# Splitting the opening projection into high-part and low-part matmul passes, with the third weight chunk's low part moved behind the last activation low half

A Trainium2 kernel in raw Bass, reviewed for correctness before it was run.

## The reference

~~~python
import jax, jax.numpy as jnp
from jax import lax
import numpy as np
D_MODEL = 1024
BATCH = 1
SEQ = 1024
DEPTH = 1
CHUNK = 64
MIX_WIDTH = D_MODEL
CONV_WIDTH = MIX_WIDTH // 2
CONV_KERNEL = 31
HGRN_WIDTH = MIX_WIDTH - CONV_WIDTH
HGRN_HEAD_DIM = 128
HGRN_HEADS = HGRN_WIDTH // HGRN_HEAD_DIM
IN_WIDTH = 2 * CONV_WIDTH + 4 * HGRN_WIDTH
D_FF = -(-8 * D_MODEL // (3 * 256)) * 256
N_MOD = 6
EPS = 1e-6
kernel_name = "hymba_conformer_hgrn2_adaln_block"
def rms_norm(x, g):
    xf = x.astype(jnp.float32)
    y = xf * lax.rsqrt(jnp.mean(xf * xf, axis=-1, keepdims=True) + EPS)
    return (y * g.astype(jnp.float32)).astype(x.dtype)
def layer_norm(x, g, b):
    xf = x.astype(jnp.float32)
    mu = jnp.mean(xf, axis=-1, keepdims=True)
    var = jnp.mean(jnp.square(xf - mu), axis=-1, keepdims=True)
    y = (xf - mu) * lax.rsqrt(var + EPS)
    return (y * g.astype(jnp.float32) + b.astype(jnp.float32)).astype(x.dtype)
def conformer_conv(val, gate, w, b, ln_g, ln_b):
    u = val * jax.nn.sigmoid(gate)
    y = lax.conv_general_dilated(
        u, w[:, None, :].astype(u.dtype), window_strides=(1,),
        padding=[(CONV_KERNEL - 1, 0)],
        dimension_numbers=('NWC', 'WIO', 'NWC'),
        feature_group_count=u.shape[-1]) + b.astype(u.dtype)
    return jax.nn.silu(layer_norm(y, ln_g, ln_b))
def hgrn2(q_raw, f_raw, i_raw, g_raw, lb, norm_g):
    B, S, _ = q_raw.shape
    n_chunks = S // CHUNK
    f32 = jnp.float32
    q = jax.nn.silu(q_raw.astype(f32))
    z = f_raw.astype(f32)
    lb = lb.astype(f32)
    log_f = jnp.logaddexp(jnp.log(lb), jnp.log1p(-lb) + jax.nn.log_sigmoid(z))
    k = (1.0 - lb) * jax.nn.sigmoid(-z)
    v = i_raw.astype(f32)
    def to_chunks(t):
        return t.reshape(B, n_chunks, CHUNK, HGRN_HEADS, HGRN_HEAD_DIM).transpose(1, 0, 3, 2, 4)
    qc, kc, vc = to_chunks(q), to_chunks(k), to_chunks(v)
    bc = jnp.cumsum(to_chunks(log_f), axis=3)
    mask = jnp.tril(jnp.ones((CHUNK, CHUNK), dtype=bool))[:, :, None]
    def step(state, inp):
        q_, k_, v_, b_ = inp
        rel = jnp.where(mask, b_[:, :, :, None, :] - b_[:, :, None, :, :], -jnp.inf)
        scores = jnp.einsum('bhtsk,bhsk->bhts', jnp.exp(rel) * q_[:, :, :, None, :], k_)
        o = (jnp.einsum('bhts,bhsv->bhtv', scores, v_)
             + jnp.einsum('bhtk,bhkv->bhtv', q_ * jnp.exp(b_), state))
        b_end = b_[:, :, -1:, :]
        state = (jnp.exp(b_end[:, :, 0, :])[..., None] * state
                 + jnp.einsum('bhsk,bhsv->bhkv', k_ * jnp.exp(b_end - b_), v_))
        return state, o
    s0 = jnp.zeros((B, HGRN_HEADS, HGRN_HEAD_DIM, HGRN_HEAD_DIM), f32)
    _, o = lax.scan(step, s0, (qc, kc, vc, bc))
    o = o.transpose(1, 0, 3, 2, 4).reshape(B, S, HGRN_HEADS, HGRN_HEAD_DIM)
    o = rms_norm(o, norm_g).reshape(B, S, HGRN_WIDTH)
    return (o * jax.nn.silu(g_raw.astype(f32))).astype(q_raw.dtype)
def setup_inputs(seed: int = 0) -> dict:
    key = jax.random.key(seed)
    ks = jax.random.split(key, 20)
    nrm = lambda k, shape, s: jax.random.normal(k, shape, jnp.float32) * s
    gain = lambda k, shape: 1.0 + nrm(k, shape, 0.05)
    return {
        "x": nrm(ks[0], (BATCH, SEQ, D_MODEL), 1.0),
        "c": nrm(ks[1], (BATCH, D_MODEL), 1.0),
        "w_ada": nrm(ks[2], (DEPTH, D_MODEL, N_MOD * D_MODEL), D_MODEL ** -0.5),
        "b_ada": nrm(ks[3], (DEPTH, N_MOD * D_MODEL), 0.02),
        "g_pre_mix": gain(ks[4], (DEPTH, D_MODEL)),
        "g_post_mix": gain(ks[5], (DEPTH, D_MODEL)),
        "w_in": nrm(ks[6], (DEPTH, D_MODEL, IN_WIDTH), D_MODEL ** -0.5),
        "conv_w": nrm(ks[7], (DEPTH, CONV_KERNEL, CONV_WIDTH), CONV_KERNEL ** -0.5),
        "conv_b": nrm(ks[8], (DEPTH, CONV_WIDTH), 0.02),
        "conv_ln_g": gain(ks[9], (DEPTH, CONV_WIDTH)),
        "conv_ln_b": nrm(ks[10], (DEPTH, CONV_WIDTH), 0.02),
        "hgrn_lower_bounds": nrm(ks[11], (DEPTH, HGRN_WIDTH), 0.1),
        "hgrn_norm_g": gain(ks[12], (DEPTH, HGRN_HEAD_DIM)),
        "w_out": nrm(ks[13], (DEPTH, MIX_WIDTH, D_MODEL), MIX_WIDTH ** -0.5),
        "g_pre_ffn": gain(ks[14], (DEPTH, D_MODEL)),
        "g_post_ffn": gain(ks[15], (DEPTH, D_MODEL)),
        "w_ffn_in": nrm(ks[16], (DEPTH, D_MODEL, 2 * D_FF), D_MODEL ** -0.5),
        "w_ffn_out": nrm(ks[17], (DEPTH, D_FF, D_MODEL), D_FF ** -0.5),
    }
def reference(x, c, w_ada, b_ada, g_pre_mix, g_post_mix, w_in, conv_w, conv_b,
              conv_ln_g, conv_ln_b, hgrn_lower_bounds, hgrn_norm_g, w_out,
              g_pre_ffn, g_post_ffn, w_ffn_in, w_ffn_out):
    lb_all = jnp.cumsum(jax.nn.softmax(hgrn_lower_bounds.astype(jnp.float32), axis=0), axis=0)
    lb_all = lb_all - lb_all[0:1]
    cond = jax.nn.silu(c)
    splits = [CONV_WIDTH, 2 * CONV_WIDTH,
              2 * CONV_WIDTH + HGRN_WIDTH,
              2 * CONV_WIDTH + 2 * HGRN_WIDTH,
              2 * CONV_WIDTH + 3 * HGRN_WIDTH]
    for l in range(DEPTH):
        mod = cond @ w_ada[l] + b_ada[l]
        sh1, sc1, gt1, sh2, sc2, gt2 = [m[:, None, :] for m in jnp.split(mod, N_MOD, axis=-1)]
        h = rms_norm(x, g_pre_mix[l]) * (1.0 + sc1) + sh1
        zin = h @ w_in[l]
        cv_val, cv_gate, q, f, i, og = jnp.split(zin, splits, axis=-1)
        out_a = conformer_conv(cv_val, cv_gate, conv_w[l], conv_b[l], conv_ln_g[l], conv_ln_b[l])
        out_b = hgrn2(q, f, i, og, lb_all[l], hgrn_norm_g[l])
        mix = jnp.concatenate([out_a, out_b], axis=-1) @ w_out[l]
        x = x + gt1 * rms_norm(mix, g_post_mix[l])
        h2 = rms_norm(x, g_pre_ffn[l]) * (1.0 + sc2) + sh2
        gate, up = jnp.split(h2 @ w_ffn_in[l], 2, axis=-1)
        y = (jax.nn.silu(gate) * up) @ w_ffn_out[l]
        x = x + gt2 * rms_norm(y, g_post_ffn[l])
    return x
_drawn_inputs = setup_inputs
def setup_inputs(seed=0):
    import zlib
    import numpy as np
    out = dict(_drawn_inputs(seed))
    spreads = {}
    factors = {'conv_b': 6.503, 'conv_ln_g': 2.985, 'conv_ln_b': 8.0, 'hgrn_norm_g': 3.073}
    for name, (base, spread) in spreads.items():
        noise = np.random.default_rng([zlib.crc32(name.encode()), seed]).standard_normal(out[name].shape)
        drawn = base * np.exp(spread * noise) if base else spread * noise
        out[name] = __import__('jax').numpy.asarray(drawn.astype(out[name].dtype))
    for name, factor in factors.items():
        out[name] = (out[name] * factor).astype(out[name].dtype)
    return out
~~~

## The kernel before

This version passed the check below.

Parts that the change does not touch are left out, as marked.

~~~python
from contextlib import ExitStack
import concourse.bass as bass
from concourse import mybir
F32 = mybir.dt.float32
F32R = mybir.dt.float32r
BF16 = mybir.dt.bfloat16
I32 = mybir.dt.int32
ALU = mybir.AluOpType
ACT = mybir.ActivationFunctionType
AX_X = mybir.AxisListType.X
ds = bass.ds
P = 128
D = 1024
S = 1024
KT = D // P
TT = S // P
HALF = 512
HALF_COLUMNS = (slice(0, HALF), slice(HALF, 2 * HALF))
QUARTERS = [slice(n * HALF // 2, (n + 1) * HALF // 2) for n in range(4)]
CHUNK = 64
TAPS = 31
HEADS = 4
CT = 4
FFT = 22
FB = FFT // 2
D_FF = FFT * P
EPS = 1e-6
HALVES = [1, 2, 4, 8, 16, 32, 64]
RAW = 2
WS = 3
N_IN = 6 * 4
N_OUT = KT
ROW_C, ROW_BADA, ROW_GPRE1, ROWS_FIRST, ROW_GPOST1, ROW_GPRE2, ROW_GPOST2 = 0, 8, 56, 64, 64, 72, 80
ROW_CB, ROW_LNG, ROW_LNB, ROW_LB, ROW_NG, ROWS = 88, 92, 96, 100, 104, 105
CONV_KINDS = (("gate", 4), ("val", 0), ("i", 16), ("f", 12), ("q", 8))
CHUNKS = [(kind, t, base + t) for t in range(4) for kind, base in CONV_KINDS] + [("og", t, 20 + t) for t in range(4)]
SLOTS = ["VT", "VT", "DIAG", "DIAG"] + ["S"] * 7 + ["KDT", "KDT", "C", "C", "O", "O", "OT", "OT"]
ACT_SLOTS = ("VT", "KDT", "O", "OT")
PLACES = [1, 1, 4, 4, 7, 10, 13, 16, 19, 22, 25, 28, 28, 30, 30, 33, 34, 39, 39]
PLACES_LAST = [0, 0, 3, 3, 5, 7, 9, 11, 13, 15, 17, 19, 19, 21, 21, 24, 25, 30, 31]
KEYS_FOR = {2: 4, 4: 5, 5: 6, 6: 7, 7: 8, 8: 9, 9: 10}
VT_LAST, S_FIRST, KDT_LAST, C_LAST, O_LAST, OT_LAST = 1, 4, 12, 14, 16, 18
U_AT = 16
OUT_HIGH = 5
ADA_RING = 2
ADA_ROWS = 3 * KT
ADA_LATE = 4
SHIFT_TILES = 5
EARLY = 3
GROUPS = ([(kt, half) for half in range(2) for kt in range(EARLY)]
          + [(kt, half) for kt in range(EARLY, KT) for half in range(2)])
LATE_TAPS = range(27, 31)
LATE_SUMS = 2 * (len(LATE_TAPS) - 1)
TAP_STEPS = 2 * (TAPS - len(LATE_TAPS))
TAPS_FIRST = [42, 35, 35, 42]
TAPS_EARLY = 11
VEC_LOADS = 9
LAST = [4, 5, 6, 7, 0, 1, 2, 3]
F0 = N_IN + N_OUT
PLAIN = [("G", 0), ("U", 0), ("G", 1), ("U", 1)]
ITEMS = ["a0", "s2", "a1", "s1", "s3", "s4", "b1"]
STEPS = len(ITEMS)
LOADED = ["a0", "b0", "b1", "a1"]
E0 = 2
PAIRS = FB - 1
N_STEPS = 2 * STEPS * PAIRS
A11, S3, A22, A12, S1, S4, S2 = range(7)
OPERAND = [A11, A12, S3, S4, S1, A22, S2]
PRODUCT_OF = [OPERAND.index(n) for n in range(7)]
TILES = 4
DOWN_PLACE = [8, 9, 10, 8, 9, 10, 11]
DOWN_SUM, DOWN_EXTRA = 11, 12
GU_HIGH, DOWN_HIGH = [13, 14, 15], [16, 17]
# ... lines 74 to 84 left out
WEIGHT_PLACES = weight_places()
END_PLACES = [WEIGHT_PLACES[FFT][k] for k in LOADED]
END_HIGH = [8, 9, WEIGHT_PLACES[FFT - 1]["s1"], 10]
# ... lines 88 to 116 left out
A_HEAD = slot_count(ACT_SLOTS, len(SLOTS))
D_HEAD = len(SLOTS) - A_HEAD
def build(nc, t_in, out):
# ... lines 120 to 126 left out
    gg_d = nc.dram_tensor("gg_rows", (2, D), F32).ap()
    ctx = ExitStack()
    with ctx:
        def sem(name):
            return ctx.enter_context(nc.semaphore(name))
        def group(specs):
            made = []
            with ExitStack() as place:
                for name, shape, dt in specs:
                    made.append(place.enter_context(nc.sbuf_tensor(name, shape, dt)))
            return made
        def keep(name, shape, dt=F32):
            return ctx.enter_context(nc.sbuf_tensor(name, shape, dt))
# ... lines 140 to 193 left out
        pair = [ctx.enter_context(nc.psum_tensor(f"pair{i}", [P, S], F32)) for i in range(4)]
# ... lines 195 to 335 left out
        OUT_K = [4, 5, 6, 0, 1, 2, 3, 7]
# ... lines 337 to 388 left out
        def apart(eng, *waits):
            for s_, n in waits:
                eng.wait_ge(s_, n)
            eng.sem_inc(passed, 1)
        block = ctx.enter_context(nc.Block())
        @block.sync
        def _(sp):
# ... lines 396 to 448 left out
            load_chunk(WS + 1)
            sp.wait_ge(h_ready, 16)
            for n in range(ADA_RING):
                load_ada(n)
# ... lines 453 to 559 left out
        def _(pool):
# ... lines 561 to 577 left out
            def mask_late():
                me.done(pool.memset(masks_late[:, :, :], 1.0))
                me.wait()
                for n, half in enumerate(HALVES):
# ... lines 582 to 586 left out
                    me.done(pool.affine_select(out=m, in_=m, compare_op=ALU.is_ge, fill=0.0, base=2 * half - 1,
                                               pattern=[[2 * half, blocks], [0, half]], channel_multiplier=-1))
            def split(j, loads, free, to=None, after_ring=False):
                apart(pool, (raw_loaded[j % RAW], loads), *([(w_used, free)] if free is not None else []),
                      *([(ring_free, 1)] if after_ring else []))
# ... lines 592 to 594 left out
                me.wait()
                pool.tensor_tensor(lo, src, hi, ALU.subtract).then_inc(w_split, 1)
            def low(g):
                pool.wait_ge(hi_done, g - WS + 1)
# ... lines 599 to 634 left out
            for q in range(2):
                pool.wait_ge(first_raw_loaded[2 * 2 + q], 16)
                pool.tensor_copy(w_hi[:, 2, HALF_COLUMNS[q]], first_raw[:, 2, HALF_COLUMNS[q]]).then_inc(third_high, 1)
            low(WS)
            pool.wait_ge(h_ready, 16)
            me.wait()
            pool.memset(pmat[:, :, :], 0.0).then_inc(p_clear, 1)
# ... lines 642 to 654 left out
            def split_plain(g):
# ... lines 656 to 662 left out
                me.wait()
                pool.tensor_tensor(w_lo[:, g % WS, :], src, w_hi[:, g % WS, :], ALU.subtract).then_inc(w_split, 1)
            def weight_full(e, k):
                return place_full(WEIGHT_PLACES[e][k])
# ... lines 667 to 782 left out
        def _(act):
# ... lines 784 to 802 left out
            def hi_parts(call, full, groups):
                for g in groups:
                    kt, half = turn_group(g)
                    if g % 2:
                        act.wait_ge(turned, 16 * call + g + 1)
                        if g > 1:
                            act.wait_ge(h_ready, 16 * call + g - 1)
                        act.activation(full(g), bank(4 * call + g % 4), ACT.Identity, scale=gs[:, call, kt:kt + 1],
                                       bias=mod[:, 24 * call + kt:24 * call + kt + 1]).then_inc(full_act, 1)
                    act.wait_ge(*modulated(call, g))
                    dst = (ha_hi if kt < 4 else hb_hi)[:, kt % 4, half * HALF:(half + 1) * HALF]
                    act.activation(dst, full(g), ACT.Copy).then_inc(hi_ready, 1)
            def squares(tiles):
                for i in tiles:
                    act.wait_ge(x_loaded[i], 16)
                    root_mean_square(x0[:, i, :], w_hi[:, 2, :], i, 0, D).then_inc(ss_ready, 1)
            def full_and_high(g):
                kt, half = GROUPS[g]
# ... lines 821 to 825 left out
                dst = (ha_hi if kt < 4 else hb_hi)[:, kt % 4, half * HALF:(half + 1) * HALF]
                act.activation(turns_of(dst), first_tile(kt, half), ACT.Copy).then_inc(hi_ready, 1)
            squares(range(4))
            act.wait_ge(first_raw_loaded[2], 16)
            act.activation(w_hi[:, 1, HALF_COLUMNS[0]], first_raw[:, 1, HALF_COLUMNS[0]], ACT.Copy).then_inc(first_high, 1)
            full_and_high(0)
            full_and_high(1)
            squares(range(4, TT))
            for g in range(2, 16):
                full_and_high(g)
            act.wait_ge(vec_ready, 2)
            act.activation(lb_tmp[:, 1, :], lb_tmp[:, 0, :], ACT.Exp).then_inc(cond_ready, 1)
            act.preload_act_table_set("sigmoid_and_others")
            def high(g):
                act.wait_ge(raw_loaded[g % RAW], raw_count(g))
                act.wait_ge(w_used, g - WS + 1)
                act.activation(w_hi[:, g % WS, :], raw[:, g % RAW, :], ACT.Copy).then_inc(hi_done, 1)
            def evacuate(g):
                kind, t, _ = CHUNKS[g]
# ... lines 845 to 852 left out
                elif g == 2:
                    act.activation(vt[:, :], pair[3][:, :], ACT.Copy).then_inc(chunk_evac, 1)
                elif kind == "i":
                    act.wait_ge(*slot_done(t - 1, VT_LAST))
# ... lines 857 to 931 left out
            def first_taps(t):
                act.wait_ge(u_evac, t + 1)
                if t:
                    act.wait_ge(y_evac, t)
                act.activation(pair[2][:, :], u[:, 0:S], ACT.Copy, scale=tap_weight(0, t)).then_inc(tap_first, 1)
            def late_products(t, some):
                for n in some:
# ... lines 939 to 947 left out
            def ln_step(piece):
# ... lines 949 to 956 left out
                if piece == 28:
                    act.wait_ge(ln_pe, 2)
                    act.activation(pair[2][:, :], pair[2][:, :], ACT.Ln, scale=1.0 / (CT * P), bias=EPS).then_inc(ln_act, 1)
                    act.wait_ge(ln_act, CT + 1)
                    act.activation(pair[2][:, :], pair[2][:, :], ACT.Exp, scale=-0.5).then_inc(ln_act, 1)
                    act.preload_act_table_set("silu_and_others")
            act.wait_ge(h_ready, 16)
            evacuate(0)
            high(WS)
            act.wait_ge(vec_ready, 3)
            for period in range(5):
                for piece in range(0 if period else 16, 40 if period < 4 else 32):
# ... lines 969 to 994 left out
            def mix_high(n, src):
                kt = OUT_K[n]
                act.activation((ha_hi if kt < 4 else hb_hi)[:, kt % 4, :], src, ACT.Copy).then_inc(mix_hi, 1)
            evacuate(N_IN - 1)
            swish(0)
# ... lines 1000 to 1090 left out
            def operands_behind(e, s):
# ... lines 1092 to 1102 left out
                if s == first + 1:
                    operand_high(bk, S2, s3_raw, (op_sum, 4 * bk + 3))
            act.wait_ge(h_ready, 32)
            silu_gate(0)
            act.wait_ge(x1_stored, 16 * TT)
# ... lines 1108 to 1139 left out
            act.wait_ge(*of_sum(FFT - 1, 6))
            act.activation(pair[1][:, :], w_hi_f[:, 0, :], ACT.Copy).then_inc(gg_copied, 1)
            for n, i in enumerate(LAST):
                act.wait_ge(end_added, n + 1)
                tail_norm(yt[:, i, :], pair[0][:, :], i)
        @block.vector
        def _(dve):
            me = Tally(dve, dve_self)
            dve.wait_ge(vec_turned, 1)
            dve.tensor_copy(vec[:, 0:ROWS_FIRST], bank(7)[:, 0:ROWS_FIRST]).then_inc(vec_ready, 1)
            dve.wait_ge(vec_ready, 1)
            me.done(dve.tensor_scalar(scale_bias[:, :], vec[:, ROW_BADA + KT:ROW_BADA + 2 * KT], 1.0, None, ALU.add))
            def other_vectors():
# ... lines 1153 to 1156 left out
                lbv = vec[:, ROW_LB:ROW_LB + HEADS]
                dve.tensor_tensor(lb_tmp[:, 0, :], lbv, lbv, ALU.subtract).then_inc(vec_ready, 1)
            def lower_bounds():
                dve.wait_ge(cond_ready, 2)
# ... lines 1161 to 1165 left out
                me.wait()
                dve.tensor_scalar(one_less_lb[:, :], lb_tmp[:, 2, :], -1.0, 1.0, ALU.mult, ALU.add).then_inc(vec_ready, 1)
            def normalise(dst, src, col, which):
                me.done(dve.reciprocal(rs[:, which, col:col + 1], rs[:, which, col:col + 1]))
# ... lines 1170 to 1189 left out
            def low_half(g):
                kt, half = GROUPS[g]
                dve.wait_ge(hi_ready, g + 1)
                cols = slice(half * HALF, (half + 1) * HALF)
                hi, lo = (ha_hi, ha_lo) if kt < 4 else (hb_hi, hb_lo)
                dve.tensor_tensor(turns_of(lo[:, kt % 4, cols]), first_tile(kt, half), turns_of(hi[:, kt % 4, cols]),
                                  ALU.subtract).then_inc(h_ready, 1)
            def first_low_part():
                dve.wait_ge(first_high, 1)
                cols = HALF_COLUMNS[0]
                dve.tensor_tensor(w_lo[:, 1, cols], first_raw[:, 1, cols], w_hi[:, 1, cols], ALU.subtract
                                  ).then_inc(first_low, 1)
            def third_low_part(q):
                dve.wait_ge(third_high, q + 1)
                cols = HALF_COLUMNS[q]
                i_ = dve.tensor_tensor(w_lo[:, 2, cols], first_raw[:, 2, cols], w_hi[:, 2, cols], ALU.subtract)
                if q:
                    i_.then_inc(w_split, 1)
            def normalise_x(i):
                dve.wait_ge(ss_ready, i + 1)
                normalise(x0[:, i, :], x0[:, i, :], i, 0).then_inc(xs_ready, 1)
            dve.wait_ge(consts_ready, 2)
            dve.wait_ge(cond_ready, 1)
            scale(0)
            shift(0)
            scale_shift(0)
            for i in range(4):
                normalise_x(i)
            first_low_part()
            scale(1)
            low_half(0)
            shift(1)
            scale_shift(1)
            scale(2)
            low_half(1)
            normalise_x(4)
            shift(2)
            scale_shift(2)
            for i in range(5, TT):
                normalise_x(i)
            low_half(2)
            scale(3)
            low_half(3)
            shift(3)
            scale_shift(3)
            low_half(4)
            scale(4)
            low_half(5)
            shift(4)
            scale_shift(4)
            other_vectors()
            for kt in range(3, KT):
                if kt == KT - 1:
                    third_low_part(0)
                low_half(2 * kt)
                if kt + 2 < KT:
                    scale(kt + 2)
                if kt == KT - 1:
                    third_low_part(1)
                low_half(2 * kt + 1)
                if kt + 2 < KT:
                    shift(kt + 2)
                    scale_shift(kt + 2)
            dve.memset(u[:, 0:TAPS - 1], 0.0)
            lower_bounds()
            def modulate(call, full, groups):
                def lo(g):
                    kt, half = turn_group(g)
                    dve.wait_ge(hi_ready, 16 * call + g + 1)
                    cols = slice(half * HALF, (half + 1) * HALF)
                    hi = (ha_hi if kt < 4 else hb_hi)[:, kt % 4, cols]
                    dve.tensor_tensor((ha_lo if kt < 4 else hb_lo)[:, kt % 4, cols], full(g), hi,
                                      ALU.subtract).then_inc(h_ready, 1)
                for g in groups:
                    kt, half = turn_group(g)
                    if g % 2 == 0:
                        dve.wait_ge(turned, 16 * call + g + 1)
                        if g >= 2:
                            dve.wait_ge(h_ready, 16 * call + g - 1)
                        dve.tensor_scalar(full(g), bank(4 * call + g % 4), gs[:, call, kt:kt + 1],
                                          mod[:, 24 * call + kt:24 * call + kt + 1], ALU.mult, ALU.add
                                          ).then_inc(full_ready, 1)
                    if g > groups[0]:
                        lo(g - 1)
                lo(groups[-1])
            def gated(t):
                dve.wait_ge(*chunk_freed(5 * t))
                dve.wait_ge(w_used, 5 * t + 2)
                if t:
                    dve.wait_ge(tap_done, TAP_STEPS * t)
                val = pair[(5 * t + 1) % 2]
                dve.tensor_tensor(u[:, TAPS - 1:TAPS - 1 + HALF], sg[:, 0:HALF], val[:, 0:HALF], ALU.mult)
                dve.tensor_tensor(backwards(u[:, :], TAPS - 1 + HALF), sg[:, HALF:S].rearrange("p (i n) -> p i n", n=P),
                                  val[:, HALF:S].rearrange("p (i n) -> p i n", n=P), ALU.mult).then_inc(u_evac, 1)
            def tap(n):
                t, m = divmod(n, TAP_STEPS)
                j, h = divmod(m, 2)
                dst = bank(4 + h)
                if j == 0:
                    dve.wait_ge(tap_first, t + 1)
                else:
                    dve.wait_ge(tap_done, n - 1)
                if m < TAP_STEPS - 2:
                    i_ = dve.scalar_tensor_tensor(out=dst, in0=tap_of(j + 1, h), scalar=tap_weight(j + 1, t), in1=dst,
                                                  op0=ALU.mult, op1=ALU.add)
                else:
                    dve.wait_ge(late_added, LATE_SUMS * (t + 1))
                    i_ = dve.tensor_tensor(dst, dst, late_taps[:, h * HALF:(h + 1) * HALF], ALU.add)
                i_.then_inc(tap_done, 1)
# ... lines 1299 to 1329 left out
            def place(t, n, half):
                for late, which in enumerate((masks, masks_late)):
                    m = which[:, HALVES.index(half), :].rearrange("s (b c) -> s b c", c=half)
                    m = m.bitcast(I32).unsqueeze(1).to_broadcast([P, 4, P // (2 * half), half])
# ... lines 1334 to 1386 left out
            def centre(t):
                dve.scalar_tensor_tensor(out=y4[:, t, :], in0=pair[2][:, :], scalar=-1.0 / (CT * P), in1=y4[:, t, :],
                                         op0=ALU.mult, op1=ALU.add).then_inc(ln_dve, 1)
            def add_square(t):
# ... lines 1391 to 1406 left out
            def split_head(n):
                kt = OUT_K[n]
                dve.wait_ge(hb_free, 1)
                dve.wait_ge(mix_ready, n + 1)
                me.done(dve.tensor_copy(hb_hi[:, kt % 4, :], ot[:, n, :]))
                me.wait()
                dve.tensor_tensor(hb_lo[:, kt % 4, :], ot[:, n, :], hb_hi[:, kt % 4, :], ALU.subtract).then_inc(mix_lo, 1)
            for period in range(5):
                if period == 1:
# ... lines 1416 to 1437 left out
            def mix_low(n, src):
                kt = OUT_K[n]
                hi, lo = (ha_hi, ha_lo) if kt < 4 else (hb_hi, hb_lo)
                dve.wait_ge(mix_hi, n - 2)
                dve.tensor_tensor(lo[:, kt % 4, :], src, hi[:, kt % 4, :], ALU.subtract).then_inc(mix_lo, 1)
            dve.wait_ge(ln_act, CT + 2)
            for t in range(CT):
                dve.tensor_tensor(y4[:, t, :], y4[:, t, :], pair[2][:, :], ALU.mult).then_inc(ln_dve, 1)
            dve.wait_ge(act_slots, HEADS * A_HEAD)
            dve.wait_ge(*chunk_freed(N_IN - 1))
# ... lines 1448 to 1522 left out
            def difference(dst, a, b):
                dve.tensor_tensor(dst, a, b, ALU.subtract).then_inc(t_full, 1)
            def token_low(count, lo, full, hi):
                dve.wait_ge(t_high, count)
                dve.tensor_tensor(lo, full, hi, ALU.subtract).then_inc(t_ready, 1)
            def gu_op(e, n, dst, in0, in1, op):
                dve.tensor_tensor(dst, in0, in1, op).then_inc(gu_sum, 1)
# ... lines 1530 to 1572 left out
            def operands_behind(e, s):
# ... lines 1574 to 1592 left out
                if s == 2:
                    operand_low(bk, S4, u1)
            dve.wait_ge(h_ready, 32)
            difference(quarter_sum(3), quarter_sum(0), early_full[:, 0, :, :])
            difference(quarter_sum(0), quarter_sum(1), quarter_sum(0))
# ... lines 1598 to 1637 left out
            def end_add(n):
                i = LAST[n]
                dve.wait_ge(end_made, n + 1)
                dve.wait_ge(combined, 2 * (n % TILES + 1))
                dve.tensor_tensor(yt[:, i, :], yt[:, i, :], pair[2 + n % 2][:, :], ALU.add).then_inc(end_added, 1)
            def fused(n):
                i = LAST[n]
                dve.wait_ge(end_added, n + 1)
                me.done(dve.tensor_tensor(pair[2 + n % 2][:, :], yt[:, i, :], pair[1][:, :], ALU.mult))
            def fused_end(n, parts):
                i = LAST[n]
                dve.wait_ge(tail_ss, TT + n + 1)
                me.done(dve.reciprocal(rs[:, 1, i:i + 1], rs[:, 1, i:i + 1]))
                me.wait()
                dve.wait_ge(x1_back[i // 2], 16)
                for cols in parts:
                    dve.scalar_tensor_tensor(out=x1[:, i, cols], in0=pair[2 + n % 2][:, cols], scalar=rs[:, 1, i:i + 1],
                                             in1=x1[:, i, cols], op0=ALU.mult, op1=ALU.add).then_inc(last_done, 1)
            for n in range(TT):
                end_add(n)
                if n == 1:
                    dve.wait_ge(gg_copied, 1)
                if 0 < n < TT - 1:
                    if n >= 3:
                        dve.wait_ge(tail_done, TT + n - 2)
                    scaled_product(LAST[n - 1], yt[:, LAST[n - 1], :], last_tmp[:, (n - 1) % 2, :], TT + n, pair[1])
                if n == TT - 2:
                    fused(n)
            fused_end(TT - 2, [slice(0, D)])
            fused(TT - 1)
            fused_end(TT - 1, [slice(0, HALF), slice(HALF, D)])
        @block.tensor
        def _(pe):
            pe.wait_ge(consts_ready, 2)
            pe.wait_ge(first_loaded, 48)
            pe.transpose(bank(7)[:, 0:ROWS_FIRST], rows_a[0:ROWS_FIRST, :], ident[0:ROWS_FIRST, 0:ROWS_FIRST]
                         ).then_inc(vec_turned, 1)
            def turn_tiles(call, src, groups):
                for g in groups:
                    kt, half = turn_group(g)
                    if g >= 4:
                        pe.wait_ge(*modulated(call, g - 4))
                    for i in range(4):
                        tile = 4 * half + i
                        pe.wait_ge(xs_ready, TT * call + tile + 1)
                        i_ = pe.transpose(bank(4 * call + g % 4)[:, i * P:(i + 1) * P],
                                          src[:, tile % src.shape[1], kt * P:(kt + 1) * P], ident[:, :])
                    i_.then_inc(turned, 1)
            def turn_x(g):
                kt, half = GROUPS[g]
                if g >= 3:
                    pe.wait_ge(full0_ready, g - 2)
                for i in range(4):
                    pe.wait_ge(xs_ready, 4 * half + i + 1)
                    i_ = pe.transpose(group_bank(g)[:, i * P:(i + 1) * P], x0[:, 4 * half + i, kt * P:(kt + 1) * P],
                                      ident[:, :])
                i_.then_inc(turned, 1)
            def project_group(g):
                kt, half = GROUPS[g]
                cols = slice(half * HALF, (half + 1) * HALF)
                w = slice(kt * P, (kt + 1) * P)
                hi, lo = (ha_hi, ha_lo) if kt < 4 else (hb_hi, hb_lo)
                pe.wait_ge(h_ready, g + 1)
                for n in range(2):
                    if kt == 0:
                        pe.wait_ge(first_low if n else first_split, 1)
                    if kt == 4:
                        pe.wait_ge(w_split, n + 1)
                    for s_, (a, b) in enumerate([(w_hi, hi), (w_hi, lo), (w_lo, hi)]):
                        i_ = pe.matmul(pair[n][:, cols], a[:, n, w], b[:, kt % 4, cols], start=kt == 0 and s_ == 0,
                                       stop=kt == KT - 1 and s_ == 2)
                    if g == 2 * KT - 1:
                        i_.then_inc(w_used, 1)
            for g in range(3):
                turn_x(g)
            pe.wait_ge(vec_loaded, 16 * VEC_LOADS)
            pe.wait_ge(vec_ready, 1)
            pe.transpose(bank(3)[:, 0:ROWS], rows_a[:, :], ident[0:ROWS, 0:ROWS])
            pe.transpose(bank(3)[:, P:P + TAPS * CT], rows_b[:, :], ident[0:TAPS * CT, 0:TAPS * CT]).then_inc(vec_turned, 1)
            project_group(0)
            project_group(1)
            for g in range(3, 6):
                turn_x(g)
            for g in range(2, 16):
                if g == 3:
                    pe.wait_ge(vec_ready, 2)
                project_group(g)
                if 6 <= g + 3 < 16:
                    turn_x(g + 3)
            def split_product(dst, slot, w_cols, x_hi, x_lo, first, last):
                wh, wl = w_hi[:, slot, w_cols], w_lo[:, slot, w_cols]
                steps = [(wh, x_hi), (wh, x_lo), (wl, x_hi)]
                for s_, (w, x) in enumerate(steps):
                    for half in range(2):
                        cols = slice(half * HALF, (half + 1) * HALF)
                        i_ = pe.matmul(dst[:, cols], w, x[:, cols], start=first and s_ == 0, stop=last and s_ == 2)
                return i_
            def project(dst, slot):
                for kt in range(KT):
                    hi, lo = (ha_hi, ha_lo) if kt < 4 else (hb_hi, hb_lo)
                    i_ = split_product(dst, slot, slice(kt * P, (kt + 1) * P), hi[:, kt % 4, :], lo[:, kt % 4, :],
                                       kt == 0, kt == KT - 1)
                return i_
            def project_first():
                pe.wait_ge(w_split, WS)
                for kt in range(KT):
                    hi, lo = (ha_hi, ha_lo) if kt < 4 else (hb_hi, hb_lo)
                    i_ = split_product(pair[3], 2, slice(kt * P, (kt + 1) * P), hi[:, kt % 4, :], lo[:, kt % 4, :],
                                       kt == 0, kt == KT - 1)
                i_.then_inc(w_used, 1)
            def pe_slot(t, n):
                half = [m for m in range(len(SLOTS)) if SLOTS[m] == SLOTS[n]].index(n)
                dst = slot_bank(t, n)
                turns = range(4 * half, 4 * half + 4)
                if len(SLOTS) * t + n >= 2:
                    pe.wait_ge(*(bank_freed(t, n - 2) if n >= 2 else bank_freed(t - 1, n + len(SLOTS) - 2)))
                kind = SLOTS[n]
                cols = lambda i: slice(i * P, (i + 1) * P)
                if kind == "VT":
                    pe.wait_ge(*chunk_freed(5 * t + 2))
                    for i in turns:
                        i_ = pe.transpose(dst[:, cols(i % 4)], vt[:, cols(i)], ident[:, :])
                elif kind == "DIAG":
                    pe.wait_ge(fk_ready, 2 * t + 2)
                    pe.wait_ge(*chunk_freed(5 * t + 4))
                    for i in turns:
                        i_ = pe.matmul(dst[:, cols(i % 4)], qk[:, 1, cols(i)], qk[:, 0, cols(i)], start=True, stop=True)
                elif kind == "S":
                    pe.wait_ge(level, 8 * t + half + 1)
                    pe.wait_ge(keys_ready, 7 * t + half + 1)
                    for i in range(4):
                        i_ = pe.matmul(dst[:, cols(i)], keys[:, half % 2, cols(i)], right_queries(i, 1 << half),
                                       start=True, stop=True)
                elif kind == "KDT":
                    pe.wait_ge(keys_done, 7 * t + 7)
                    for i in turns:
                        i_ = pe.transpose(dst[:, cols(i % 4)], qk[:, 1, cols(i)], ident[:, :])
                elif kind == "C":
                    pe.wait_ge(*bank_freed(t, KDT_LAST))
                    for i in turns[:3] if half else turns:
                        i_ = pe.matmul(dst[:, cols(i % 4)], kdt[:, i, :], v[:, i, :], start=True, stop=True)
                elif kind == "O":
                    pe.wait_ge(*bank_freed(t, C_LAST if half else C_LAST - 1))
                    for i in turns:
                        o = dst[:, cols(i % 4)]
                        i_ = pe.matmul(o, pmat[:, i, :], v[:, i, :], start=True, stop=i == 0, skip_group_check=True)
                        if i:
                            i_ = pe.matmul(o, qk[:, 0, cols(i)], state[:, i, :], start=False, stop=True,
                                           skip_group_check=True)
                else:
                    pe.wait_ge(*bank_freed(t, O_LAST if half else O_LAST - 1))
                    for i in turns:
                        i_ = pe.transpose(dst[:, cols(i % 4)], on[:, i, :], ident[:, :])
                i_.then_inc(pe_slots, 1)
            def channel_sums(dst, src):
                for half in range(2):
                    cols = slice(half * HALF, (half + 1) * HALF)
                    i_ = pe.matmul(dst[:, cols], ones[:, :], src[:, cols], start=True, stop=True)
                i_.then_inc(ln_pe, 1)
            def ln_step(piece):
                if piece == 16:
                    pe.wait_ge(ln_added, CT - 1)
                    channel_sums(pair[2], ln_sum_[:, :])
                if piece == 26:
                    pe.wait_ge(ln_added, 2 * (CT - 1))
                    pe.wait_ge(ln_dve, CT)
                    channel_sums(pair[2], ln_sum_sq[:, :])
            for period in range(5):
                for piece in range(0 if period else 16, 40 if period < 4 else 32):
# ... lines 1807 to 1816 left out
                    if g == N_IN - 1:
                        kt = (kt + 4) % KT
                    hi, lo = (ha_hi, ha_lo) if kt < 4 else (hb_hi, hb_lo)
                    i_ = split_product(pair[g % 2], g % WS, slice(kt * P, (kt + 1) * P), hi[:, kt % 4, :],
                                       lo[:, kt % 4, :], n == 0, n == KT - 1)
                    if n == KT - 1:
                        i_.then_inc(w_used, 1)
# ... lines 1824 to 1829 left out
            def token_product(dst, x_hi, x_lo, wh, wl, first, last):
                for s_, (x, w) in enumerate([(x_hi, wh), (x_hi, wl), (x_lo, wh)]):
                    for half in range(2):
                        cols = slice(half * HALF, (half + 1) * HALF)
                        i_ = pe.matmul(dst[:, cols], x, w[:, cols], start=first and s_ == 0, stop=last and s_ == 2)
                return i_
            def out_tile(i, steps):
                tokens = slice(i * P, (i + 1) * P)
                for n in steps:
                    if i == (2 if n < WS else 0):
                        pe.wait_ge(w_split, N_IN + n + 1)
                        pe.wait_ge(mix_lo, n + 1)
                    kt = OUT_K[n]
                    hi, lo = (ha_hi, ha_lo) if kt < 4 else (hb_hi, hb_lo)
                    g = N_IN + n
                    wh, wl = ((w_hi[:, g % WS, :], w_lo[:, g % WS, :]) if n < WS else
                              (wo_hi[:, n - WS, :], wo_lo[:, n - WS, :]))
                    i_ = token_product(out_pair(i), hi[:, kt % 4, tokens], lo[:, kt % 4, tokens], wh, wl,
                                       n == 0, n == N_OUT - 1)
                return i_
# ... lines 1850 to 1870 left out
            for i in (TT - 2, TT - 1):
                out_tile(i, range(WS, N_OUT)).then_inc(w_used, 1)
            pe.wait_ge(h_ready, 16 + 8)
            def project_part(dst, slot, kt, half):
                cols = slice(half * HALF, (half + 1) * HALF)
                hi, lo = (ha_hi, ha_lo) if kt < 4 else (hb_hi, hb_lo)
                w = slice(kt * P, (kt + 1) * P)
                wh, wl = w_hi[:, slot, w], w_lo[:, slot, w]
                for s_, (a, x) in enumerate([(wh, hi), (wh, lo), (wl, hi)]):
                    i_ = pe.matmul(dst[:, cols], a, x[:, kt % 4, cols], start=kt == 0 and s_ == 0,
                                   stop=kt == KT - 1 and s_ == 2)
                return i_
            def gate_up(e):
# ... lines 1884 to 1887 left out
            def gu_product(e, s):
# ... lines 1889 to 1909 left out
                for n in range(4):
                    w = slice(n * P, (n + 1) * P)
                    for s_, (a, x) in enumerate([(wh, x_hi), (wh, x_lo), (wl, x_hi)]):
                        i_ = pe.matmul(dst, a[:, w], x[:, n, :], start=s in (0, 1, 3, 4) and n == 0 and s_ == 0,
                                       stop=n == 3 and s_ == 2, skip_group_check=True)
                i_.then_inc(gu_done, 1)
            def down_tile(k):
# ... lines 1917 to 1924 left out
                if k >= TILES:
                    pe.wait_ge(down_read, k - TILES + 1)
                tokens = slice(t * P, (t + 1) * P)
                hi, lo = op_hi[:, OPERAND[q], tokens], op_lo[:, OPERAND[q], tokens]
                wh, wl = place_part(DOWN_HIGH[d % 2]), place_part(DOWN_PLACE[q])
                for s_, (x, w) in enumerate([(hi, wh), (hi, wl), (lo, wh)]):
                    i_ = pe.matmul(bank(4 + t), x, w, start=q % 2 == 0 and s_ == 0, stop=s_ == 2, skip_group_check=True)
                i_.then_inc(down_made, 1)
# ... lines 1933 to 1966 left out
            for kt in range(KT):
                pe.wait_ge(h_ready, 16 + 8 + kt + 1)
                for n in range(2):
                    i_ = project_part(pair[n], (F0 + n) % WS, kt, 1)
# ... lines 1971 to 1982 left out
_SHAPES = [("x", (1, S, D)), ("c", (1, D)), ("w_ada", (1, D, 6 * D)), ("b_ada", (1, 6 * D)), ("g_pre_mix", (1, D)),
# ... lines 1984 to 1987 left out
def kernel(**inputs):
# ... lines 1989 to 1997 left out
    for name, shape in _SHAPES:
# ... lines 1999 to 2005 left out
        t_in[name] = nc.dram_tensor(f"in_{name}", a.shape, mybir.dt.from_np(a.dtype), kind="ExternalInput").ap()
    out = nc.dram_tensor("out", (1, S, D), F32, kind="ExternalOutput").ap()
# ... lines 2008 to 2011 left out
~~~

## The change

The opening input projection is a three-term split product, and two of its terms need only the high half of the activations. The change lets the PE start those two terms as soon as ScalarE has written the high half, and adds the low-half term one group later, so VectorE's subtraction leaves the PE's critical path. VectorE's work on the third weight chunk moves behind the last activation low half. The third chunk's projection likewise runs its `w_hi` terms first and waits for `w_lo` only before its final term.

~~~diff
--- before.py
+++ after.py
@@ -1238,19 +1238,17 @@
             shift(4)
             scale_shift(4)
             other_vectors()
             for kt in range(3, KT):
-                if kt == KT - 1:
-                    third_low_part(0)
                 low_half(2 * kt)
                 if kt + 2 < KT:
                     scale(kt + 2)
-                if kt == KT - 1:
-                    third_low_part(1)
                 low_half(2 * kt + 1)
                 if kt + 2 < KT:
                     shift(kt + 2)
                     scale_shift(kt + 2)
+            for q in range(2):
+                third_low_part(q)
             dve.memset(u[:, 0:TAPS - 1], 0.0)
             lower_bounds()
             def modulate(call, full, groups):
                 def lo(g):
@@ -1691,40 +1689,52 @@
                     pe.wait_ge(xs_ready, 4 * half + i + 1)
                     i_ = pe.transpose(group_bank(g)[:, i * P:(i + 1) * P], x0[:, 4 * half + i, kt * P:(kt + 1) * P],
                                       ident[:, :])
                 i_.then_inc(turned, 1)
-            def project_group(g):
+            def group_high(g):
                 kt, half = GROUPS[g]
                 cols = slice(half * HALF, (half + 1) * HALF)
                 w = slice(kt * P, (kt + 1) * P)
-                hi, lo = (ha_hi, ha_lo) if kt < 4 else (hb_hi, hb_lo)
-                pe.wait_ge(h_ready, g + 1)
+                hi = ha_hi if kt < 4 else hb_hi
+                pe.wait_ge(hi_ready, g + 1)
                 for n in range(2):
                     if kt == 0:
                         pe.wait_ge(first_low if n else first_split, 1)
                     if kt == 4:
                         pe.wait_ge(w_split, n + 1)
-                    for s_, (a, b) in enumerate([(w_hi, hi), (w_hi, lo), (w_lo, hi)]):
-                        i_ = pe.matmul(pair[n][:, cols], a[:, n, w], b[:, kt % 4, cols], start=kt == 0 and s_ == 0,
-                                       stop=kt == KT - 1 and s_ == 2)
+                    for s_, a in enumerate([w_hi, w_lo]):
+                        pe.matmul(pair[n][:, cols], a[:, n, w], hi[:, kt % 4, cols], start=kt == 0 and s_ == 0, stop=False)
+            def group_low(g):
+                kt, half = GROUPS[g]
+                cols = slice(half * HALF, (half + 1) * HALF)
+                w = slice(kt * P, (kt + 1) * P)
+                lo = ha_lo if kt < 4 else hb_lo
+                pe.wait_ge(h_ready, g + 1)
+                for n in range(2):
+                    i_ = pe.matmul(pair[n][:, cols], w_hi[:, n, w], lo[:, kt % 4, cols], start=False, stop=kt == KT - 1)
                     if g == 2 * KT - 1:
                         i_.then_inc(w_used, 1)
             for g in range(3):
                 turn_x(g)
             pe.wait_ge(vec_loaded, 16 * VEC_LOADS)
             pe.wait_ge(vec_ready, 1)
             pe.transpose(bank(3)[:, 0:ROWS], rows_a[:, :], ident[0:ROWS, 0:ROWS])
             pe.transpose(bank(3)[:, P:P + TAPS * CT], rows_b[:, :], ident[0:TAPS * CT, 0:TAPS * CT]).then_inc(vec_turned, 1)
-            project_group(0)
-            project_group(1)
+            for g in range(2):
+                group_high(g)
+                group_low(g)
+            group_high(2)
             for g in range(3, 6):
                 turn_x(g)
-            for g in range(2, 16):
-                if g == 3:
-                    pe.wait_ge(vec_ready, 2)
-                project_group(g)
-                if 6 <= g + 3 < 16:
+            group_low(2)
+            pe.wait_ge(vec_ready, 2)
+            for g in range(3, 16):
+                group_high(g)
+                if g > 3:
+                    group_low(g - 1)
+                if g + 3 < 16:
                     turn_x(g + 3)
+            group_low(15)
             def split_product(dst, slot, w_cols, x_hi, x_lo, first, last):
                 wh, wl = w_hi[:, slot, w_cols], w_lo[:, slot, w_cols]
                 steps = [(wh, x_hi), (wh, x_lo), (wl, x_hi)]
                 for s_, (w, x) in enumerate(steps):
@@ -1738,13 +1748,21 @@
                     i_ = split_product(dst, slot, slice(kt * P, (kt + 1) * P), hi[:, kt % 4, :], lo[:, kt % 4, :],
                                        kt == 0, kt == KT - 1)
                 return i_
             def project_first():
+                pe.wait_ge(third_high, 2)
+                for kt in range(KT):
+                    hi, lo = (ha_hi, ha_lo) if kt < 4 else (hb_hi, hb_lo)
+                    for x in (hi, lo):
+                        for cols in HALF_COLUMNS:
+                            pe.matmul(pair[3][:, cols], w_hi[:, 2, kt * P:(kt + 1) * P], x[:, kt % 4, cols],
+                                      start=kt == 0 and x is hi, stop=False)
                 pe.wait_ge(w_split, WS)
                 for kt in range(KT):
-                    hi, lo = (ha_hi, ha_lo) if kt < 4 else (hb_hi, hb_lo)
-                    i_ = split_product(pair[3], 2, slice(kt * P, (kt + 1) * P), hi[:, kt % 4, :], lo[:, kt % 4, :],
-                                       kt == 0, kt == KT - 1)
+                    hi = ha_hi if kt < 4 else hb_hi
+                    for cols in HALF_COLUMNS:
+                        i_ = pe.matmul(pair[3][:, cols], w_lo[:, 2, kt * P:(kt + 1) * P], hi[:, kt % 4, cols], start=False,
+                                       stop=kt == KT - 1)
                 i_.then_inc(w_used, 1)
             def pe_slot(t, n):
                 half = [m for m in range(len(SLOTS)) if SLOTS[m] == SLOTS[n]].index(n)
                 dst = slot_bank(t, n)
~~~

## The check

The check is the build for the chip, then a run in the instruction-level simulator with its race detector on. The run must end, and the outputs must be finite and agree with the reference within bounds. The ways it can end:

A. it passes
B. a data race: two accesses to the same memory (SBUF, PSUM or DRAM) that nothing orders, a PSUM bank conflict among them
C. a semaphore race: a wait that different increments can meet, or an increment or clear that is not ordered with a wait and can change what the wait sees
D. deadlock or hang: instructions wait on each other for ever, whether the build finds the cycle, the simulator stops, or the run times out
E. NaN or inf turns up in an output or on the way
F. wrong values: finite, but they differ from the reference by more than the check allows
G. a read of memory that was never written or still holds another tile's data, or an access out of bounds
H. the build refuses the kernel: no space, an operand or instruction that the hardware rules do not allow, or a check of the builder such as low-precision accumulation
I. the chip stops the program with an error

## The review, before the run

**PSUM accumulation (safe).** Each (n, half) owns one bank of `pair[0]` or `pair[1]`.
- `start` falls on the first `w_hi` matmul of g=0 (half 0) and g=3 (half 1).
- The new order is high 3, high 4, low 3, ..., high 15, low 14, low 15. For half 0, low 12 precedes high 14 and low 14 is last. For half 1, low 13 precedes high 15 and low 15 is last. `stop=kt == KT - 1` therefore closes each bank.
- In `project_first`, `x is hi` at kt 0 gives one start in each bank of `pair[3]`.

The Trainium skill's PSUM page asks for one clearing matmul at the head of each bank's group, and that holds.

**Activation operands (safe).** `group_high` waits `hi_ready, g + 1`, which only ScalarE increments, in g order. `group_low` waits `h_ready, g + 1` before reading `lo`.

**Bank 3 (safe).** It holds the turned vectors. Group 3 is the first to overwrite it, and `pe.wait_ge(vec_ready, 2)` still stands before `group_high(3)`.

**Deadlock (none found).** `turn_x(3..5)` still precede the `vec_ready` wait, so DVE can reach `other_vectors()`. `turn_x(6..15)` are issued at g=3..12, three groups ahead of their use. `group_high(2)` itself waits only for ScalarE's `hi_ready`, and the turns it needs are already issued.

**`w_used` (safe).** It is incremented by `group_low(15)` for n=0 and n=1. The last `w_lo` reads, in `group_high(15)`, are earlier on the PE.

**`w_hi[:, 2]` (safe).** `third_high` is incremented only by Pool, and the PE waits for 2.

**`w_split` (the place that deserves the least trust).** It counts one increment per weight chunk, as `w_split, N_IN + n + 1` later shows. Chunks 0 and 1 bring it to 2. Chunk 2's increment is DVE's `third_low_part(1)`. Chunk 3's is Pool's `low(WS)`; its increment line is left out, but the count requires it.

`low(WS)` is released by this chain:
1. DVE's `low_half(15)` raises `h_ready` to 16.
2. `group_low(15)` raises `w_used` to 1.
3. ScalarE's `high(WS)` waits `w_used, 1` and raises `hi_done`.
4. Pool's `low(WS)` raises `w_split`.

Before the change, `third_low_part(1)` preceded `low_half(15)` on DVE. The whole chain therefore followed chunk 2's increment, and the third increment could only be DVE's.

Now `third_low_part` follows `low_half(15)`. Pool's increment for chunk 3 and DVE's increment for chunk 2 both start from `h_ready` 16, and nothing shown orders them. ScalarE's `vec_ready, 3` wait would order them, but it comes after `high(WS)`.

So `pe.wait_ge(w_split, WS)` in `project_first` can be met as 2 + DVE or as 2 + Pool. In the second case the PE would read `w_lo[:, 2]` before it is written. DVE's two 512-column subtractions should win against an evacuation, a copy and a Pool subtraction, so the values would probably be right. A race detector does not accept timing as an order. The new `third_high` wait covers only `w_hi`.

**`first_raw` (second doubt).** DVE now reads `first_raw[:, 2]` after `h_ready` reaches 16. That count releases SP's `load_ada`, Pool's `memset(pmat...)` and ScalarE's `evacuate(0)`. If any of those buffers shares the early memory with `first_raw`, there is also a data race. The allocation lines are left out, although `group()` is built to let tensors overlay.

**Numerics (safe).** The same three terms are summed in another order.

Chances: A 12%, B 22%, C 60%, D 2%, E 1%, F 1%, G 1%, H 1%, I 0%.

Forecast: C

## The result

The version failed with a semaphore race.

~~~text
SemaphoreRace: PE (I-6776) waits for semaphore $159 w_split >= 3, which can be met by DVE (I-4052) (incremented it to 3) and also by DVE (I-4052) (incremented it to 3), Pool (I-818) (incremented it to 4), Pool (I-826) (incremented it to 5): on hardware the wait may pass after either.
~~~

## The repair

A later version passed the same check. Against the failing version:

~~~diff
--- before.py
+++ after.py
@@ -629,18 +629,19 @@
                 i_.then_inc(w_split if q else first_split, 1)
             mask_late()
             split_first(0, 0)
             for g in range(2):
                 split_first(g, 1)
             pool.wait_ge(ss_ready, TT)
             for q in range(2):
                 pool.wait_ge(first_raw_loaded[2 * 2 + q], 16)
                 pool.tensor_copy(w_hi[:, 2, HALF_COLUMNS[q]], first_raw[:, 2, HALF_COLUMNS[q]]).then_inc(third_high, 1)
+            pool.wait_ge(w_split, WS)
             low(WS)
             pool.wait_ge(h_ready, 16)
             me.wait()
             pool.memset(pmat[:, :, :], 0.0).then_inc(p_clear, 1)
             for g in range(2, N_IN):
                 if g > 20:
                     mix_head(g - 21)
                 if WS <= g + 2 < N_IN:
                     low(g + 2)
~~~

## Why

**The fault.** `w_split` carries increments from two engines, and the change removed the order between them.

- Pool raises it to 2 for chunks 0 and 1, by `i_.then_inc(w_split if q else first_split, 1)` in `split_first(g, 1)` for two values of g.
- DVE raises it once for chunk 2, in `third_low_part(1)`.
- Pool raises it again for later chunks, starting with `low(WS)`, which is chunk 3.

In `project_first`, the PE waits `pe.wait_ge(w_split, WS)`, that is 3, and takes this to mean that `w_lo[:, 2]` is written.

**Before the change.** In the trip kt = 7, DVE ran `third_low_part(0)`, `low_half(14)`, `third_low_part(1)`, `low_half(15)`. The chunk 3 chain began with `low_half(15)`:

1. `h_ready` reached 16.
2. `project_group(15)` could run and raised `w_used`.
3. `high(WS)` passed `act.wait_ge(w_used, g - WS + 1)`, which is 1, and raised `hi_done`.
4. `low(WS)` passed `pool.wait_ge(hi_done, g - WS + 1)` and raised `w_split`.

DVE's increment stood ahead of the head of that chain, so the third increment could only be DVE's.

**After the change.** The loop `for q in range(2): third_low_part(q)` stands behind `low_half(15)`. `group_low(15)` still waits for `h_ready` 16 and still starts the chain, so DVE's increment for chunk 2 and Pool's for chunk 3 now run side by side.

A value of 3 may mean 2 + DVE or 2 + Pool. In the simulated run DVE reached 3 and Pool reached 4 and 5. The message says that the wait may also pass on a set that includes the Pool increments. If Pool came first, the PE could read `w_lo[:, 2]` before DVE finished writing it.

**The repair.** `pool.wait_ge(w_split, WS)` is placed ahead of `low(WS)`. At that point only Pool's own two increments and DVE's one can have happened, so 3 can be met only by DVE. Every later Pool increment then follows DVE's. The PE's wait for 3 therefore always means that chunk 2 is complete.

This is a cure: the missing order now exists, and the PE's wait is unchanged. It adds no cycle. `third_low_part` waits on `third_high`, and Pool raises that before the new wait.

**What has nothing to do with it.** The split into `group_high` and `group_low`, and the reordered matmuls in `project_first`, stayed in the version that passed. The added `pe.wait_ge(third_high, 2)` orders the write of `w_hi[:, 2]`, not that of `w_lo[:, 2]`. Moving `third_low_part(1)` back ahead of `low_half(15)` should also restore the order (not run).

**Not settled.**
- Which code lines I-818 and I-826 are. The counts 4 and 5 fit chunks 3 and 4.
- Whether the chunk 4 increment was itself unordered with DVE's. `w_used` reaches 2 at `group_low(15)`, which `high(4)` needs. The call to `high(4)` is not among the printed lines, and ScalarE waits `vec_ready, 3` soon after `high(WS)`.
- Whether DVE's late `first_raw` read also raced with Pool's `memset(pmat...)` in the failing version. The repair's wait orders that pair too.

## On a chip

It could do harm: the Trainium skill's page "Trainium Architecture — The Big Picture" states that the engines run in parallel and synchronize only through semaphores, so a Pool increment arriving first would let the PE multiply by unfinished or stale bytes of `w_lo[:, 2]` and so give wrong values. By the code, Pool's increment comes only after the last PE group, a ScalarE copy and a Pool subtraction, so DVE would probably win; no chip run is shown.

## The review in hindsight

The review named the cause and chose the right letter. The deciding step was following what releases `low(WS)` link by link, from `low_half(15)` through `w_used` and `hi_done`, and then comparing where `third_low_part` stood on DVE before and after the move. It then stated the two ways to reach 3: "2 + DVE or as 2 + Pool".

The review followed only chunk 3, while the message lists two Pool increments. The two `w_used` increments in `group_low(15)` also satisfy `high(4)`'s own wait for `w_used` 2, but no call to `high(4)` is printed ahead of ScalarE's `vec_ready, 3` wait, which DVE meets after its chunk 2 increment, so the second Pool increment does not show the review's two cases to be wrong.

The second doubt, `first_raw` sharing memory, was not what the check reported. The repaired version passed with the SP and ScalarE releases on `h_ready` unchanged, so the check found no race with what those two release. The repaired run does not test the Pool memset, because the repair orders it as well.

## What to carry to other kernels

When a counting semaphore is incremented by 1 from more than one engine, a wait for n is sound if every later-numbered increment is ordered after all of the first n. When an instruction that increments such a semaphore is moved later in its queue, check what the instructions it was moved behind release on other engines, and whether that leads to another increment of the same semaphore. In the repair here, a wait on the other producer for the earlier count, placed before its next increment, restored the order; check that such a wait can be met by the intended increments alone and that it closes no cycle of waits.
